# A change to a kernel

A Trainium2 kernel in raw Bass. Each change is traced through the code before it is run; then its result is given, and at the end why.

## The inputs

From the reference program:

~~~python
D_MODEL = 1024
BATCH = 1
SEQ = 512
DEPTH = 1
DEC_BATCH = 8
DEC_SEQ = 4
PAST_LEN = 2048
PAGE_SIZE = 128
SSD_HEADS = 8
SSD_HEAD_DIM = 64
SSD_INNER = SSD_HEADS * SSD_HEAD_DIM
SSD_GROUPS = 2
SSD_STATE = 128
SSD_CONV = 4
SSD_CHUNK = 128
CONV_DIM = SSD_INNER + 2 * SSD_GROUPS * SSD_STATE
ATT_HEADS = 8
ATT_HEAD_DIM = 64
ATT_INNER = ATT_HEADS * ATT_HEAD_DIM
IDX_HEADS = 8
IDX_DIM = 64
TOPK_MAX = 256
Q_BLOCK = 128
N_BUCKETS = 32
MAX_DISTANCE = 128
MEM_TOKENS = 256
MEM_HEADS = 4
MEM_HEAD_DIM = 128
MEM_INNER = MEM_HEADS * MEM_HEAD_DIM
PEER_HEADS = 8
PEER_KEYS = 128
PEER_EXPERTS = PEER_KEYS * PEER_KEYS
PEER_HALF = 128
PEER_QDIM = 2 * PEER_HALF
PEER_TOPK = 16
PEER_BLOCK = 128
MIX_WIDTH = SSD_INNER + ATT_INNER
IN_SPLITS = (SSD_INNER, CONV_DIM, SSD_HEADS, ATT_INNER, ATT_INNER, ATT_INNER, IDX_HEADS * IDX_DIM, IDX_DIM, IDX_HEADS)
IN_COLS = sum(IN_SPLITS)
ALPHA = (2.0 * DEPTH) ** 0.25
BETA = (8.0 * DEPTH) ** -0.25
LN_EPS = 1e-5
~~~

The reference program's inputs, by name, type and shape:

~~~text
x_prompt: float32 [1, 512, 1024]
mem_prompt: float32 [1, 256, 1024]
x_sample: float32 [8, 4, 1024]
cache_k: float32 [161, 128, 8, 64]
cache_v: float32 [161, 128, 8, 64]
cache_kidx: float32 [161, 128, 64]
cache_mem_k: float32 [8, 256, 4, 128]
cache_mem_v: float32 [8, 256, 4, 128]
state_ssm: float32 [8, 8, 64, 128]
state_conv: float32 [8, 3, 1024]
page_table: int32 [8, 16]
w_in: float32 [1024, 3664]
conv_w: float32 [4, 1024]
conv_b: float32 [1024]
dt_bias: float32 [8]
a_log: float32 [8]
d_skip: float32 [8]
ssd_norm_w: float32 [512]
rel_bias: float32 [32, 8]
w_out: float32 [1024, 1024]
ln1_g: float32 [1024]
ln1_b: float32 [1024]
w_cq: float32 [1024, 512]
w_ck: float32 [1024, 512]
w_cv: float32 [1024, 512]
w_co: float32 [512, 1024]
ln2_g: float32 [1024]
ln2_b: float32 [1024]
peer_wq: float32 [1024, 2048]
peer_subkeys: float32 [8, 2, 128, 128]
peer_u: float32 [16384, 1024]
peer_v: float32 [16384, 1024]
ln3_g: float32 [1024]
ln3_b: float32 [1024]
~~~

## The kernel

This version passes the check below. Parts that the changes do not touch are left out, as marked.

~~~python
import itertools
from contextlib import ExitStack
import numpy as np
import concourse.bass as bass
from concourse import mybir
F32 = mybir.dt.float32
F32R = mybir.dt.float32r
I32 = mybir.dt.int32
U32 = mybir.dt.uint32
ALU = mybir.AluOpType
ACT = mybir.ActivationFunctionType
AX_X = mybir.AxisListType.X
P = 128
D = 1024
KD = D // P
SEQ, NB, TS = 512, 8, 4
NS = NB * TS
NT = SEQ + NS
HALF = NT // 2
NTILE = SEQ // P + 1
STILE = NTILE - 1
H, HD = 8, 64
# ... lines 23 to 27 left out
KV_RING, KV_STEP = 12, 256
# ... lines 29 to 62 left out
    def __call__(self, ins, sem=None):
        sem = self.own if sem is None else sem
        self.count_up(ins, sem)
        self.eng.wait_ge(sem, self.count[id(sem)])
class Ctx:
    def __init__(self, nc, A):
        self.nc, self.A = nc, A
# ... lines 70 to 74 left out
    def keep(self, stack, name, shape, side="left"):
        return stack.enter_context(self.nc.sbuf_tensor(name, shape, F32, side=side))
    def sem(self, name, software_dma=False):
        s = self.nc.alloc_semaphore(name)
        if not software_dma:
            self.sems.append(s)
        return s
# ... lines 82 to 99 left out
STEPS_IN_FRONT = 8
NST = PAST // KV_STEP
# ... lines 102 to 122 left out
def kv_slot(c, n):
    return c.kv_first[:, n % KV_RING] if n % KV_RING < 4 else c.kv_rest[:, n % KV_RING - 4]
def load_unit(c, eng, n):
# ... lines 126 to 129 left out
    for j in range(pages):
        at = (g * (NB // 2) + b) * NPAGE + q * pages + j
        page = eng.value_load(c.ptab[0:1, at:at + 1], min_val=0, max_val=src.shape[0] - 1)
        eng.dma_start(kv_slot(c, n)[:, j * 512:(j + 1) * 512],
                      src[bass.ds(page, 1)].rearrange("a p n -> p (a n)")).then_inc(c.kv_in[n % KV_RING], 16)
def load_kidx(c, eng, first, end, arrived):
    for n in range(first, min(end, NB * NPAGE)):
        b, j = n // NPAGE, n % NPAGE
        half = slice(HD * (b % 2), HD * (b % 2) + HD)
        page = eng.value_load(c.ptab[0:1, n:n + 1], min_val=0, max_val=c.A["kidxT"].shape[0] - 1)
        eng.dma_start(c.kidx[half, b // 2, j * PAGE:(j + 1) * PAGE],
                      c.A["kidxT"][bass.ds(page, 1)].rearrange("a d n -> d (a n)")).then_inc(arrived, 16)
def unit(kind, i, b):
    return (kind * 2 * NST + i) * (NB // 2) + b
def arrived(c, n):
    return c.kv_in[n % KV_RING], 16 * (KV_STEP // PAGE) * (n // KV_RING + 1)
def steps_used(c, i):
    return (c.key["log_mm"], i + 1 + i // NST) if i < 2 * NST else (c.v_used, i - 2 * NST + 1)
def load_units(c, eng, parity, first, end):
    for n in range(first + parity, end, 2):
        eng.wait_ge(*steps_used(c, (n - KV_RING) // (NB // 2)))
        load_unit(c, eng, n)
def logit_bank(c, i):
    return c.bank[(2 if i < STEPS_IN_FRONT else 5) + (i + i // NST) % 2]
def key_step(c, i):
# ... lines 155 to 159 left out
    if m >= 2:
        pe.wait_ge(z["logit"], m - 1)
# ... lines 162 to 174 left out
    if q == NST - 1:
        m += 1
        dst = c.bank[(2 if i < STEPS_IN_FRONT else 5) + m % 2]
        pe.wait_ge(z["logit"], m - 1)
        nc.tensor.matmul(dst[:, 0:NS], c.RB.rearrange("k b h t -> k (b h t)"),
                         c.key_const["bucket_keys"][:, 512:PART], start=True, stop=False)
        for k in range(4):
            ins = nc.tensor.matmul(dst[:, 0:NS], c.Q[:, g, k].rearrange("p b h t -> p (b h t)"), c.kT[:, k, SEQ:NT],
                                   start=False, stop=k == 3)
        ins.then_inc(z["log_mm"], 1)
def key_logits(c, i):
# ... lines 186 to 190 left out
    if q < NST - 2:
        nc.scalar.activation(dst, src[:, 0:KV_STEP], ACT.Identity, bias=c.farb[:, 0:1]).then_inc(z["logit"], 1)
    else:
        nc.scalar.activation(dst, src[:, 0:KV_STEP], ACT.Copy).then_inc(z["logit"], 1)
    if q == NST - 1:
        m += 1
        act.wait_ge(z["log_mm"], m + 1)
        src = c.bank[(2 if i < STEPS_IN_FRONT else 5) + m % 2]
        nc.scalar.activation(c.LS[:, g, PAST:NKEY], src[:, 0:NS], ACT.Copy).then_inc(z["logit"], 1)
def stage_front(c):
    nc, A, bank = c.nc, c.A, c.bank
    RING = 3
    NROWS = (NB + 1) * (TS + 3)
    with ExitStack() as es:
        def sb(name, shape, dt=F32):
            return es.enter_context(nc.sbuf_tensor(name, shape, dt))
# ... lines 207 to 210 left out
        xT = sb("xT", [P, KD, NT])
        wblk = sb("wblk", [P, RING, KD, P])
        wrow = c.kidx[:].rearrange("p (i r) n -> p i (r n)", i=2).rearrange("p i (k n) -> p i k n", k=KD)
# ... lines 214 to 223 stand in the diff
        xsN, BN = c.key_room[:, 0:512], spare[:, 3712:3968]
        dtN, u, w2 = (spare[:, at:at + NTILE * H].rearrange("p (t h) -> p t h", t=NTILE) for at in (3968, 4008, 4048))
        aN = sb("aN", [P, NTILE, H])
        negA = sb("negA", [P, H])
        w1 = sb("sp_1", [P, NTILE, H])
        aexp = spare[:, 2176:3200].rearrange("p (h n) -> p h n", h=H)
# ... lines 230 to 242 stand in the diff
        ssmo = aexp[:, 0:4]
        stT = c.kqT[:].rearrange("p k n -> p (k n)")[:, 0:NB * 512].rearrange("p (b n) -> p b n", b=NB)
        xddm = stT[0:NS]
# ... lines 246 to 248 left out
        NKC, HB, HT = PAST // 512, NB // 2, H * TS
        qiS = xd[:, 0:HB * 2 * HT].rearrange("p (b two h t) -> p b two h t", b=HB, two=2, h=H)
        sel_const = xd[:, 256:256 + NSEL]
        w_mask = sel_const[:, 0:2 * NS].rearrange("p (g n) -> p g n", g=2)
        low_new, lowneg_new, t_sel = (sel_const[:, at:at + n] for at, n in ((2 * NS, NS), (3 * NS, NS), (4 * NS, TS)))
        Wsel = xd[:, 400:400 + 2 * NS].rearrange("p (g n) -> p g n", g=2)
        wx = xd[0:NS, 464:464 + HT].rearrange("p (h t) -> p h t", h=H)
        wv = xd[:, 496:498]
# ... lines 257 to 259 left out
        mvT = spent[:, 3072:3584].rearrange("p (i m) -> p i m", i=2)
        names = ("const", "conv_in", "wsmall_in", "state_conv_in", "mem_in", "stT_in", "stN_in", "bias_in", "filled",
                 "emptied", "pad", "crow_st", "mem_st", "bias_st")
        f = {n: c.sem("front_" + n, n in ("const", "crow_st", "mem_st")) for n in names}
# ... lines 264 to 270 stand in the diff
        names = ("dt_pre", "dt_e", "tr_mm", "a_ready", "cum_mm", "seg_pre", "decay", "ea_done",
                 "m_ready", "y_mm", "y_done", "rms_pre", "rms_sqrt", "yn_ready", "ynT_mm", "ynT_ev",
                 "xdd_ready", "st_mm", "h_ready", "ho_mm", "ho_ev", "ns_mm", "ns_ev", "eD_mm", "eD_done", "ctm",
                 "store")
# ... lines 275 to 288 left out
        for j in range(4):
            slots += [("k", j, 0), ("k", j, 1)] + ([("krow", j - 1)] if j else [])
        slots += [("krow", 3), ("krow", 4)]
        at = {name: g for g, name in enumerate(slots)}
        last_of = {b: max(g for n, g in at.items() if n[:2] == b) for b in blocks}
        def slot(name):
            return bank[6 + at[name] % 2]
        def by_head(ap, n, width=HD):
            return ap.unsqueeze(2).to_broadcast([n, H, width])
        with nc.Block() as block:
            @block.sync
            def _(sp):
# ... lines 301 to 309 left out
                sp.dma_start(wsmall[:], A["w_small"]).then_inc(f["wsmall_in"], 16)
# ... lines 311 to 331 left out
                sp.dma_start(c.bias_rows.rearrange("p (h m) -> h p m", h=H),
                             bias_row[:].unsqueeze(1).to_broadcast([H, P, 3 * P])).then_inc(f["bias_st"], 16)
# ... lines 334 to 341 left out
                    weights(i)
                load_kidx(c, sp, 0, 2 * NPAGE, c.ki_in)
                sp.wait_ge(s["ho_ev"], 1)
# ... lines 345 to 350 stand in the diff
                    load_kidx(c, sp, 6 * NPAGE + 8 * (i - 18), 6 * NPAGE + 8 * (i - 17), c.ki_in)
                sp.dma_start(c.key_packed, A["att_const"][:, KEY_AT:KEY_END]).then_inc(c.key["c_in"], 16)
                sp.dma_start(c.relbS, A["rel_bias_rows"]).then_inc(c.key["c_in"], 16)
                weights(22)
                sp.wait_ge(ix["idx_mm"], 2 * (NKC + 1))
                for n in range(4, KV_RING, 2):
# ... lines 357 to 360 left out
                load_unit(c, sp, 0)
                load_unit(c, sp, 2)
                weights(25)
# ... lines 364 to 370 stand in the diff
            @block.tensor
            def _(pe):
                def take(name):
                    if at[name] >= 2:
                        pe.wait_ge(f["emptied"], at[name] - 1)
                    return slot(name)
# ... lines 377 to 385 left out
                def small():
                    dst = [take(("small", q)) for q in range(2)]
                    pe.wait_ge(f["wsmall_in"], 16)
                    for k in range(KD):
                        pe.wait_ge(x_in[k], 16)
                        for q in range(2):
                            ins = nc.tensor.matmul(dst[q][0:NSMALL, 0:HALF], wsmall[:, k],
# ... lines 393 to 403 left out
                def wide_rows(kind, t):
# ... lines 405 to 407 left out
                    for k in range(KD):
# ... lines 409 to 411 left out
                        else:
                            ins = nc.tensor.matmul(dst[k % 4 * NS:(k % 4 + 1) * NS], xT[:, k, SEQ:NT], wrow[:, i, k],
# ... lines 414 to 419 left out
                def bias_rows():
# ... lines 421 to 448 left out
                def key_rows(j):
                    dst = take(("krow", j))
# ... lines 451 to 454 left out
                    else:
                        for i in range(4):
                            ins = nc.tensor.transpose(dst[0:NS, i * P:(i + 1) * P], c.kT[:, i, SEQ:NT], c.ident[:])
                    ins.then_inc(f["filled"], 1)
                def turn(t):
# ... lines 460 to 465 left out
                    ins.then_inc(s["tr_mm"], 1)
# ... lines 467 to 479 left out
                def outputs(t):
# ... lines 481 to 484 left out
                    for h in range(H):
                        ins = nc.tensor.matmul(bank[4][0:n, h * HD:(h + 1) * HD], M[0:n, h, 0:n],
                                               xd[0:n, h * HD:(h + 1) * HD], start=True, stop=True)
# ... lines 488 to 500 left out
                    if t < STILE:
                        pe.wait_ge(s["xdd_ready"], t + 1)
                        for g in range(2):
                            ins = nc.tensor.matmul(bank[1][:, g * 256:(g + 1) * 256], BN[:, g * P:(g + 1) * P],
                                                   xdd[:, g * 256:(g + 1) * 256], start=True, stop=True)
# ... lines 506 to 513 left out
                def new_states():
# ... lines 515 to 523 left out
                    ins.then_inc(s["eD_mm"], 1)
# ... lines 525 to 585 left out
                bias_rows()
# ... lines 587 to 660 left out
            def _(act):
                link = Link(act, a_own)
                def empty(name, pairs):
                    act.wait_ge(f["filled"], at[name] + 1)
                    for n, (dst, src) in enumerate(pairs):
                        ins = nc.scalar.activation(dst, src, ACT.Copy)
                    ins.then_inc(f["emptied"], 1)
                def conv_input(j):
                    src = slot(("x", j, 0))
                    empty(("x", j, 0), [(convin_p[:, j, 3:3 + HALF], src[:, 0:HALF])])
                    src, n = slot(("x", j, 1)), SEQ - HALF
                    empty(("x", j, 1), [(convin_s[:, j, 0:NB, 3:3 + TS],
# ... lines 673 to 675 left out
                def conv_output(k):
                    act.wait_ge(conv_done, 2 * (k + 1))
                    nc.scalar.activation(xbcT[k][:, 0:SEQ], acc[:, k % 2, 0:SEQ], ACT.Silu,
                                         bias=convb[:, k:k + 1]).then_inc(xbc_ready, 1)
                    nc.scalar.activation(xbcT[k][:, SEQ:NT], acc[:, k % 2, SEQ:NT], ACT.Silu,
                                         bias=convb[:, k:k + 1]).then_inc(xbc_ready, 1)
                def gate(t):
# ... lines 683 to 687 left out
                    nc.scalar.activation(z[0:n, t], slot(name)[0:n], ACT.Silu).then_inc(f["emptied"], 1)
                def value(t):
                    name = ("v", t) if t < STILE else ("vsum",)
                    empty(name, [(c.v[0:rows(t), t], slot(name)[0:rows(t)])])
                def partial(kind):
                    empty((kind, STILE), [(parts, slot((kind, STILE)))])
                def halves(kind, j, dst):
                    for q in range(2):
                        empty((kind, j, q), [(dst[:, q * HALF:(q + 1) * HALF], slot((kind, j, q))[:, 0:HALF])])
                def memory(j):
# ... lines 698 to 701 left out
                    empty(("mem", j), [(c.mkT[:, j] if j < MH else mvT[:, j % 2], slot(("mem", j))[:, 0:MEM])])
                def memory_rows(j):
                    dst = (mko if j < MH else c.mv)[:, :, (j % MH) * P:(j % MH + 1) * P]
                    empty(("memrow", j), [(dst, slot(("memrow", j))[:, 0:MEM].rearrange("p (m n) -> p m n", m=2))])
                def conv_rows(i):
# ... lines 707 to 715 stand in the diff
                    nc.scalar.activation(seg[0:n, :, 0:n], seg[0:n, :, 0:n], ACT.Exp).then_inc(s["decay"], 1)
                    nc.scalar.activation(ea[0:n, :], acum[0:n, :], ACT.Exp).then_inc(s["ea_done"], 1)
                    nc.scalar.activation(dte[0:n, :], dte[0:n, :], ACT.Exp).then_inc(s["ea_done"], 1)
# ... lines 719 to 729 left out
                def relus(t):
                    nk = (t + 1) * P
                    for h in range(H):
# ... lines 733 to 736 left out
                        nc.scalar.activation(relu[:, h % 2, 0:nk], bank[h % 2][:, 0:nk], ACT.Relu,
                                             scale=HD ** -0.5).then_inc(relu_done, 1)
                def sample_relus():
                    act.wait_ge(s["store"], 32)
                    for g in range(2):
                        for q in range(NKC + 1):
# ... lines 743 to 745 left out
                            nc.scalar.activation(part_scores[:, g, q * 512:q * 512 + w], bank[2 + n % 2][:, 0:w],
                                                 ACT.Relu, scale=HD ** -0.5).then_inc(ix["relu"], 1)
                def sample_past():
                    act.wait_ge(f["bias_st"], 16)
                    act.wait_ge(ix["sel_mm"], 1)
                    nc.scalar.activation(c.scores[:, 0:512], bank[4][:], ACT.Copy).then_inc(ix["past"], 1)
                for q in range(2):
                    empty(("small", q), [(c.kiT[0:NSMALL, q * HALF:(q + 1) * HALF],
                                          slot(("small", q))[0:NSMALL, 0:HALF])])
                act.wait_ge(f["state_conv_in"], 16)
                conv_input(0)
                src = slot(("smallrow",))
                empty(("smallrow",), [(c.small[:, 0:STILE], src[:, 0:STILE * NSMALL].rearrange("p (t n) -> p t n", t=STILE)),
# ... lines 759 to 767 left out
                empty(("bias",), [(bias_row[:], slot(("bias",))[0:H, 0:3 * P])])
# ... lines 769 to 798 left out
                act.wait_ge(s["eD_mm"], 1)
# ... lines 800 to 836 left out
            def _(dve):
# ... lines 838 to 893 left out
                for t in range(NTILE):
# ... lines 895 to 899 left out
                    dve.wait_ge(s["tr_mm"], t + 1)
# ... lines 901 to 953 left out
                link(V.tensor_copy(aexp64, by_head(aN[0:NS, STILE], NS)))
                for b in range(NB):
                    link(V.tensor_scalar(xddm[:, b], xdd[0:NS, :], c.bsel[:, b:b + 1], None, ALU.mult),
# ... lines 957 to 979 left out
                def sample_queries():
# ... lines 981 to 983 left out
                    for half in range(2):
                        for i in range(2):
                            lo = HD * i
                            src = (c.qiT[:, :, SEQ:NT] if i == half else c.swapped[:])[lo:lo + HD]
                            link(V.tensor_copy(qi[lo:lo + HD, i, half],
# ... lines 989 to 994 left out
                def sample_weights():
# ... lines 996 to 999 left out
                    dve.wait_ge(f["bias_st"], 16)
# ... lines 1001 to 1045 left out
            def _(pool):
# ... lines 1047 to 1051 left out
                pool.dma_start(c.kiT[HD:P], c.kiT[0:HD]).then_inc(c.ki_twice, 16)
# ... lines 1053 to 1060 left out
                pool.dma_start(A["kidx_p"].rearrange("(t p) n -> p t n", p=P),
                               c.small[:, 0:STILE, S_KI:S_KI + HD]).then_inc(store, 16)
                pool.dma_start(A["kidx_s"], c.small[0:NS, STILE, S_KI:S_KI + HD]).then_inc(store, 16)
# ... lines 1064 to 1067 left out
                pool.dma_start(A["v_p"].rearrange("(t p) n -> p t n", p=P), c.v[:, 0:STILE]).then_inc(store, 16)
                pool.dma_start(A["v_s"], c.v[0:NS, STILE]).then_inc(store, 16)
# ... lines 1070 to 1073 left out
                for lo in (0, HD):
                    pool.dma_start(c.swapped[lo:lo + HD], c.qiT[HD - lo:P - lo, :, SEQ:NT]).then_inc(c.swap_in, 16)
                pool.wait_ge(ix["idx_mm"], 2 * (NKC + 1))
                for n in range(5, KV_RING, 2):
                    load_unit(c, pool, n)
                pool.wait_ge(ix["sel_mm"], 1)
                for n in range(1, 4, 2):
                    load_unit(c, pool, n)
                load_units(c, pool, 1, KV_RING, KV_RING + 12)
                for j in range(5):
# ... lines 1084 to 1100 stand in the diff
    NTP = SEQ // P
    BW = 2 * P
    HT, HB = H * TS, NB // 2
    NKC = PAST // 512
    UP = KV_STEP // PAGE
    KF = STEPS_IN_FRONT
    stop_k = SAMPLE_K
# ... lines 1108 to 1114 stand in the diff
        mx, den, rden = sb("mx", [P, 2, H]), sb("den", [P, 2, H]), sb("rden", [P, H])
        o = sb("att", [P, 512])
        LS = c.LS
        scS, wk, vals = c.scores[:, 0:PART], c.left, c.vals
# ... lines 1119 to 1127 left out
        PTS = sb("PTS", [P, NPAGE + 1, P])
        low5, ngm, denS, rdenS = sb("mxS", [P, 2, NKC + 1]), *(sb(n, [P, 2]) for n in ("ngm", "denS", "rdenS"))
        Om = sb("OmS", [P, 2, 512])
# ... lines 1131 to 1137 stand in the diff
        z = {n: c.sem("dsas_" + n) for n in names}
        logit = c.key["logit"]
        v_used = c.v_used
        d_own = c.sem("att_dve")
        def slot(n):
            return kv_slot(c, n)
        NU = 4 * NST * HB
# ... lines 1145 to 1158 stand in the diff
                    n, half, nk = t * H + h, slice(HD * (h % 2), HD * (h % 2) + HD), (t + 1) * P
                    if n >= 2:
                        pe.wait_ge(s["logit"], t * H + h // 2 * 2)
                    nc.tensor.matmul(bank[h % 2][:, 0:nk], c.qT[half, h // 2, cols(t)],
                                     c.kT[half, h // 2, 0:nk], start=True, stop=True).then_inc(s["qk_mm"], 1)
                def attend(t, between):
                    def turn(h):
                        n = t * H + h
                        pe.wait_ge(s["exp"], n + 1)
                        if n >= 2:
                            pe.wait_ge(s["pt"], n - 1)
                        for k in range(t + 1):
                            ins = nc.tensor.transpose(bank[2 + h % 2][:, k * P:(k + 1) * P],
                                                      E[:, h % 2, k * P:(k + 1) * P], c.ident[:])
                        ins.then_inc(s["tr_mm"], 1)
                    def pv(h):
                        pe.wait_ge(s["pt"], t * H + h + 1)
                        for k in range(t + 1):
                            ins = nc.tensor.matmul(bank[4][:, h * HD:(h + 1) * HD], PT[:, h % 2, k],
                                                   c.v[:, k, h * HD:(h + 1) * HD], start=k == 0, stop=k == t)
                        ins.then_inc(s["pv_mm"], 1)
                    if t:
                        qk(t, 0)
                        qk(t, 1)
                        for step, i in between.get(-1, ()):
                            step(i)
                        pe.wait_ge(s["attT"], t)
                        pe.wait_ge(z["masked"], NKC + 1)
                    for pair in range(4):
                        turn(2 * pair)
                        if pair < 3:
                            qk(t, 2 * pair + 2)
                            qk(t, 2 * pair + 3)
                        turn(2 * pair + 1)
                        pv(2 * pair)
                        pv(2 * pair + 1)
                        for step, i in between.get(pair, ()):
                            step(i)
                def turn_out(t):
                    pe.wait_ge(s["att"], t + 1)
                    pe.wait_ge(s["pt"], (t + 1) * H)
                    for k in range(4):
                        ins = nc.tensor.transpose(bank[2][:, k * P:(k + 1) * P], o[:, k * P:(k + 1) * P], c.ident[:])
                    ins.then_inc(s["attT_mm"], 1)
# ... lines 1203 to 1208 left out
                def sample_masks(g):
                    pe.wait_ge(z["mask"], 1)
                    pe.wait_ge(logit, (g + 1) * (NST + 1))
                    if g == 0:
                        pe.wait_ge(s["pt"], H)
                    else:
                        pe.wait_ge(z["pt"], 5)
# ... lines 1216 to 1223 left out
                def sample_turn(g):
                    pe.wait_ge(z["exp"], g + 1)
                    pe.wait_ge(z["masked"], (g + 1) * (NKC + 1))
                    pe.wait_ge(logit, 2 * (NST + 1))
                    for q in range(5):
                        if 5 * g + q >= 2:
                            pe.wait_ge(z["pt"], 5 * g + q - 1)
# ... lines 1231 to 1234 left out
                        ins.then_inc(z["tr_mm"], 1)
                def v_step(i):
                    g, q = i // NST, i % NST
                    if q == 0:
                        pe.wait_ge(z["pt"], 5 * (g + 1))
                    for b in range(HB):
                        pe.wait_ge(*arrived(c, unit(1, i, b)))
                    for j in range(UP):
                        for b in range(HB):
                            ins = nc.tensor.matmul(bank[7 - g][b * HT:(b + 1) * HT, :],
                                                   PTS[:, q * UP + j, b * HT:(b + 1) * HT],
                                                   slot(unit(1, i, b))[:, j * 512:(j + 1) * 512],
                                                   start=q == 0 and j == 0, stop=False)
                    ins.then_inc(v_used, 1)
                    if q == NST - 1:
                        nc.tensor.matmul(bank[7 - g][:], PTS[0:NS, NPAGE], c.v[0:NS, STILE],
                                         start=False, stop=True).then_inc(z["pv_mm"], 1)
# ... lines 1252 to 1262 left out
                attend(0, {0: ((k_step, 9),), 1: ((k_step, 10),), 2: ((k_step, 11),), 3: ((k_step, 12),)})
# ... lines 1264 to 1269 left out
                attend(1, {-1: ((sample_turn, 0),), 0: ((v_step, 0),), 1: ((v_step, 1),), 2: ((v_step, 2),),
                           3: ((v_step, 3), (sample_masks, 1))})
                turn_out(1)
                attend(2, {-1: ((v_step, 4),), 0: ((v_step, 5), (v_step, 6)), 1: ((v_step, 7), (sample_turn, 1)),
                           2: ((v_step, 8),), 3: ((v_step, 9),)})
                turn_out(2)
                attend(3, {-1: ((v_step, 10),), 0: ((v_step, 11),), 1: ((v_step, 12),), 2: ((v_step, 13),)})
# ... lines 1277 to 1282 left out
            def _(act):
                def attend(t, between={}):
                    nk = (t + 1) * P
                    def exp(h):
                        n = t * H + h
                        act.wait_ge(s["logit"], n + 1)
                        if n >= 2:
                            act.wait_ge(s["tr_mm"], n - 1)
                        nc.scalar.activation(E[:, h % 2, 0:nk], L[:, h % 2, 0:nk], ACT.Exp, scale=-1.0,
                                             bias=mx[:, t % 2, h:h + 1],
                                             accum_out=den[:, t % 2, h:h + 1]).then_inc(s["exp"], 1)
                    def spread(h):
                        n = t * H + h
                        act.wait_ge(s["tr_mm"], n + 1)
                        if n >= 2:
                            act.wait_ge(s["pv_mm"], n - 1)
                        nc.scalar.activation(PT[:, h % 2, 0:t + 1], bank[2 + h % 2][:, 0:nk].rearrange(
                            "p (k q) -> p k q", q=P), ACT.Copy).then_inc(s["pt"], 1)
                    if t >= 2:
                        act.wait_ge(s["att"], t - 1)
                    for pair in range(4):
                        exp(2 * pair)
                        exp(2 * pair + 1)
                        if pair == 0:
                            for step, i in between.get(-1, ()):
                                step(i)
                        spread(2 * pair)
                        spread(2 * pair + 1)
                        for step, i in between.get(pair, ()):
                            step(i)
                def turn_out(t):
                    act.wait_ge(s["attT_mm"], t + 1)
                    nc.scalar.activation(c.mixedT[:, 4:8, cols(t)], bank[2][:].rearrange("p (k q) -> p k q", k=4),
                                         ACT.Copy).then_inc(s["attT"], 1)
                def logits(i):
                    key_logits(c, i)
                def sample_exp(g):
                    act.wait_ge(z["max"], g + 1)
                    nc.scalar.activation(LS[:, g], LS[:, g], ACT.Exp, scale=-1.0, bias=ngm[:, g:g + 1],
                                         accum_out=denS[:, g:g + 1]).then_inc(z["exp"], 1)
                def sample_turn(g):
                    if g:
                        act.wait_ge(z["pv_mm"], g)
                    for q in range(5):
                        n = 5 * g + q
                        act.wait_ge(z["tr_mm"], n + 1)
                        if q < 4:
                            nc.scalar.activation(PTS[:, 4 * q:4 * q + 4],
                                                 bank[5 + n % 2][:].rearrange("p (k r) -> p k r", k=4),
                                                 ACT.Copy).then_inc(z["pt"], 1)
                        else:
                            nc.scalar.activation(PTS[0:NS, NPAGE], bank[5 + n % 2][0:NS, 0:P],
                                                 ACT.Copy).then_inc(z["pt"], 1)
# ... lines 1336 to 1342 left out
                attend(0, {0: ((logits, 9),), 1: ((logits, 10),), 2: ((logits, 11),), 3: ((logits, 12),)})
# ... lines 1344 to 1347 left out
                attend(1, {-1: ((sample_turn, 0),)})
                sample_exp(1)
                turn_out(1)
                attend(2, {1: ((sample_turn, 1),)})
                turn_out(2)
                attend(3)
# ... lines 1354 to 1357 left out
            def _(dve):
                V = nc.vector
                link = Link(dve, d_own)
                def last_rounds(first, end):
                    pick_rounds(c, link, c.sc_last[:], STILE - 1, first, end)
                def attend(t, after={}):
                    nk = (t + 1) * P
                    far = max(0, nk - BW)
                    for h in range(H):
                        n = t * H + h
                        dve.wait_ge(s["qk_mm"], n + 1)
                        if n >= 2:
                            dve.wait_ge(s["exp"], n - 1)
                        ps, l = bank[h % 2], L[:, h % 2]
                        a = VEC["bias_far"][0] + h
                        if far:
                            link(V.tensor_scalar(l[:, 0:far], ps[:, 0:far], HD ** -0.5, c.vecs[:, a:a + 1],
                                                 ALU.mult, ALU.add))
                        link(V.scalar_tensor_tensor(l[:, far:nk], ps[:, far:nk], HD ** -0.5,
                                                    T[:, h, BW - (nk - far):BW], ALU.mult, ALU.add))
                        link(V.tensor_tensor_reduce(out=by_tile(l[:, 0:nk]), in0=by_tile(l[:, 0:nk]),
                                                    in1=mask_of(c, t), scale=-1.0, scalar=3e38, op0=ALU.add,
                                                    op1=ALU.min, accum_out=mx[:, t % 2, h:h + 1]), s["logit"])
                        if h in after:
                            step, *args = after[h]
                            step(*args)
                def scale_out(t):
                    dve.wait_ge(s["exp"], (t + 1) * H)
                    link(V.reciprocal(rden[:], den[:, t % 2]))
                    dve.wait_ge(s["pv_mm"], (t + 1) * H)
                    if t:
                        dve.wait_ge(s["attT_mm"], t)
                    link(V.tensor_tensor(o[:].rearrange("p (h d) -> p h d", h=H),
                                         bank[4][:].rearrange("p (h d) -> p h d", h=H),
                                         rden[:].unsqueeze(2).to_broadcast([P, H, HD]), ALU.mult), s["att"])
# ... lines 1393 to 1421 left out
                def mask_logits(g):
# ... lines 1423 to 1431 left out
                def sample_out(g):
                    dve.wait_ge(z["exp"], g + 1)
                    link(V.reciprocal(rdenS[:, g:g + 1], denS[:, g:g + 1]))
                    dve.wait_ge(z["pv_mm"], g + 1)
                    link(V.scalar_tensor_tensor(Om[:, g], bank[7 - g][:], rdenS[:, g:g + 1], omask,
                                                ALU.mult, ALU.mult), z["om"])
# ... lines 1438 to 1454 stand in the diff
                sample_out(0)
                sample_out(1)
def layer_norm(c, link, r, mv, n, gb, out, pre, sqrt_done, count, done):
# ... lines 1458 to 1468 left out
def stage_mix_memory(c):
    nc, A, bank = c.nc, c.A, c.bank
    mkT, mv_ = c.mkT, c.mv
    last = NTILE - 1
    with ExitStack() as es:
        def sb(name, shape, dt=F32):
            return es.enter_context(nc.sbuf_tensor(name, shape, dt))
# ... lines 1476 to 1495 left out
        names = ("gb", "wcq", "wco", "mix", "res1", "pre1", "sqrt1", "h1", "q_mm", "q_ev", "qm", "log_mm", "max", "exp",
                 "prob", "trp_mm", "pt", "o_mm", "oT", "co_mm", "res2", "pre2", "sqrt2", "h2", "tr_mm", "tr", "mk_in",
# ... lines 1498 to 1504 left out
        with nc.Block() as block:
            @block.sync
            def _(sp):
                def rows_in(i):
                    src = A["x_rows"][i * P:(i + 1) * P] if i < last else A["x_rows"][SEQ:NT]
# ... lines 1510 to 1534 left out
            def _(pe):
# ... lines 1536 to 1559 left out
                def transpose_h(i, done):
# ... lines 1561 to 1567 left out
                    ins.then_inc(s["tr_mm"], 1)
# ... lines 1569 to 1582 left out
                def queries_sample(transposed):
                    pe.wait_ge(s["tr"], transposed)
                    pe.wait_ge(s["q_ev"], last)
                    for k in range(KD):
                        ins = nc.tensor.matmul(bank[1][k % 4 * NS:(k % 4 + 1) * NS, :], c.hT[:, k, SEQ:NT], wcq[:, k],
# ... lines 1588 to 1603 left out
                def logits(i):
                    if i < last:
                        pe.wait_ge(s["q_ev"], i + 1)
                    if i:
                        pe.wait_ge(s["pt"], i)
# ... lines 1609 to 1630 left out
                def transpose_sample():
                    pe.wait_ge(s["exp"], NTILE)
# ... lines 1633 to 1636 left out
                def outs_sample():
                    pe.wait_ge(s["pt"], NTILE)
# ... lines 1639 to 1655 left out
                def outs(i):
                    n = rows(i)
                    pe.wait_ge(s["pt"], i + 1)
# ... lines 1659 to 1721 left out
            def _(act):
# ... lines 1723 to 1730 left out
                def store_hT(i):
                    n = rows(i)
                    act.wait_ge(s["tr_mm"], next(used))
# ... lines 1734 to 1744 left out
                def exps(i):
# ... lines 1746 to 1749 left out
                    if i == last:
                        nc.scalar.activation(Pm[:, i % 2, 0], bank[6][:, 0:MEM], ACT.Exp, bias=mx[:, i % 2, 0:1],
                                             scale=SCALE, accum_out=den[:, i % 2, 0:1]).then_inc(s["exp"], 1)
# ... lines 1753 to 1760 left out
                    ins.then_inc(s["exp"], 1)
                def weights(i):
# ... lines 1763 to 1769 left out
                    ins.then_inc(s["pt"], 1)
# ... lines 1771 to 1782 left out
                def weights_sample():
# ... lines 1784 to 1789 left out
                    ins.then_inc(s["pt"], 1)
# ... lines 1791 to 1837 left out
            def _(dve):
# ... lines 1839 to 1866 left out
                def probs(i):
                    n, Pt = rows(i), Pm[:, i % 2]
                    dve.wait_ge(s["exp"], i + 1)
# ... lines 1870 to 1897 left out
                dve.wait_ge(s["exp"], NTILE)
# ... lines 1899 to 1952 left out
class RouteBuffers:
    def __init__(self, c, stack):
        def sb(name, shape, dt=F32):
            return stack.enter_context(c.nc.sbuf_tensor(name, shape, dt))
# ... lines 1957 to 1970 left out
    nc, A, bank = c.nc, c.A, c.bank
    NJ = 2 * PH
    RING = WQ_RING
    S, hH, hL = c.S, c.hH, c.hL
# ... lines 1975 to 2091 left out
U_STEP = 4
# ... lines 2093 to 2129 left out
def stage_activate(c):
    nc, A, bank = c.nc, c.A, c.bank
    S, hH, hL = c.S, c.hH, c.hL
    with ExitStack() as es:
        def sb(name, shape, dt=F32):
            return es.enter_context(nc.sbuf_tensor(name, shape, dt))
# ... lines 2136 to 2216 left out
        with nc.Block() as block:
# ... lines 2218 to 2326 left out
            def _(dve):
# ... lines 2328 to 2396 left out
                def route(p, st, i):
                    if p == 0:
                        slot = st * U_STEP + i
# ... lines 2400 to 2451 left out
def stage_experts(c):
    nc, A, bank = c.nc, c.A, c.bank
    with ExitStack() as es:
        def sb(name, shape, dt=F32):
            return es.enter_context(nc.sbuf_tensor(name, shape, dt))
# ... lines 2457 to 2487 left out
        with nc.Block() as block:
            @block.sync
            def _(sp):
# ... lines 2491 to 2494 left out
                def body(r, b):
# ... lines 2496 to 2499 left out
                    sp.dma_start(G[p], A["gates"][g] if r is None else
                                 A["gates"][bass.ds(g, 1)].rearrange("a p n -> p (a n)")).then_inc(G_in[p], 16)
# ... lines 2502 to 2512 left out
                for i, t in enumerate(FINAL):
# ... lines 2514 to 2518 left out
                    sp.dma_start(dst, out[0:rows(t), t]).then_inc(fin["store"], 16)
                sp.wait_ge(fin["store"], 16 * NTILE)
# ... lines 2521 to 2579 left out
            def _(dve):
# ... lines 2581 to 2614 left out
                def body(r, b):
                    g, p = at(r, 2, b), b % 2
                    first = r is None and b == 0
                    for j in range(GS):
# ... lines 2619 to 2625 left out
                        if j == (GS - 1 if first else 0):
                            V.tensor_copy(wnow[:, p], gws[:, g * GR:(g + 1) * GR] if r is None else
                                          gws[:, bass.ds(g * GR, GR)]).then_inc(w_taken, 1)
# ... lines 2629 to 2701 left out
def build(nc, A, upto=99, dump=None):
    c = Ctx(nc, A)
    with c.stack, ExitStack() as right:
        c.ident = c.keep(c.stack, "ident", [P, P])
        c.iota = c.keep(c.stack, "iota", [P, P])
        c.tri = c.keep(c.stack, "tri", [P, P])
        c.low = c.keep(c.stack, "low", [P, P])
        c.lowneg = c.keep(c.stack, "lowneg", [P, P])
        c.ones = c.keep(c.stack, "ones", [P, P])
        c.triS = c.keep(c.stack, "triS", [NS, NS])
        c.lowS = c.keep(c.stack, "lowS", [NS, NS])
        c.lowSneg = c.keep(c.stack, "lowSneg", [NS, NS])
        c.onesS = c.keep(c.stack, "onesS", [NS, NS])
        c.bsel = c.keep(c.stack, "bsel", [NS, NB])
        c.bcol = c.keep(c.stack, "bcol", [P, NB, NS])
        c.vecs = c.keep(c.stack, "vecs", [P, NVEC])
        c.fold = c.keep(c.stack, "fold", [P, NS])
# ... lines 2719 to 2721 left out
        c.mkT, c.mv = c.keep(memory, "mkT", [P, MH, MEM]), c.keep(memory, "mv_rows", [P, 2, 512])
        with ExitStack() as mid:
            c.mixedT = c.keep(mid, "mixedT", [P, KD, NT])
            with ExitStack() as att:
                c.qT = c.keep(att, "qT", [P, 4, NT])
                c.kqT = c.keep(att, "kqT", [P, 8, NT])
                c.kT, c.qiT = c.kqT[:, 0:4], c.kqT[:, 4:8]
                c.kiT = c.keep(att, "kiT", [P, NT])
                c.v = c.keep(att, "v", [P, NTILE, 512])
                c.small = c.keep(att, "small", [P, NTILE, NSMALL])
# ... lines 2732 to 2734 left out
                c.swapped = c.keep(att, "qi_swapped", [P, 4, NS])
                c.bias_rows = nc.dram_tensor("bias_rows", [P, H * 3 * P], F32, kind="Internal").ap()
                c.ptab = att.enter_context(nc.sbuf_tensor("ptab", [1, NB * NPAGE], I32))
                c.sc_last = c.keep(att, "scores_last", [P, SEQ])
                c.max8 = c.keep(att, "max8", [P, 8])
                c.scores = c.keep(att, "scores_sample", [P, 6 * P])
                listed = c.qiT.rearrange("p k n -> p (k n)")
                c.left, c.vals = listed[:, 0:PART], listed[:, PART:PART + SAMPLE_K]
                c.room = c.keep(att, "room", [P, KD * (SEQ + 3) + KD * (NB + 1) * (TS + 3)])
                c.kidx = c.keep(att, "kidx", [P, NB // 2, PAST], "right")
                c.kv_first = c.room[:, 0:4 * 1024].rearrange("p (s n) -> p s n", s=4)
                c.kv_rest = c.kidx[:].rearrange("p r n -> p (r n)").rearrange("p (s n) -> p s n", s=KV_RING - 4)
                c.LS = c.keep(att, "logitsS", [P, 2, NKEY])[:]
                c.Q = c.keep(att, "Qblk", [P, 2, 4, NB // 2, H, TS])[:]
                c.key_room = c.keep(att, "key_room", [P, 1024])[:]
# ... lines 2750 to 2753 left out
                        c.key_const[name] = c.key_packed[:, at:at + n]
                        at += n
                c.RB = c.key_room[:, 640:768].rearrange("k (b h t) -> k b h t", b=NB // 2, h=H)
# ... lines 2757 to 2762 stand in the diff
            if dump and upto <= 4:
                return dump(c)
            c.reset_semaphores()
            c.h = c.keep(right, "h", [P, NTILE, D], "right")
            hTs = right.enter_context(ExitStack())
            c.hT = c.keep(hTs, "hT", [P, KD, NT], "right")
            c.G = c.keep(hTs, "Gtile", [P, KD * D], "right")
# ... lines 2770 to 2773 left out
        c.res0, c.resS = c.keep(c.stack, "res_first", [P, 3, PH * TOPK]), c.keep(c.stack, "res_sample", [P, 3, 2 * TOPK])
        c.ids, c.dot = c.stack.enter_context(nc.sbuf_tensor("gather_ids", [P, NG, GR], U32)), c.keep(c.stack, "dots", [P, NG, GR])
# ... lines 2776 to 2778 left out
        c.S = c.keep(c.stack, "S", [P, STILE - 1, 2 * PH * NKEYS])
        c.acts = c.keep(c.stack, "acts", [P, RA, ND])
# ... lines 2781 to 2785 left out
        with ExitStack() as routed:
# ... lines 2787 to 2789 left out
            c.S0_last = c.hT[:].rearrange("p k n -> p (k n)")[:, KD * NT - 2 * NKEYS:KD * NT]
            c.ug = c.keep(routed, "u_gather", [P, RG, D])
            c.ug_in = [c.sem(f"ug_in{i}", True) for i in range(RG)]
            c.u = c.keep(routed, "u_raw", [P, RAW, KD, P])
# ... lines 2794 to 2797 left out
def shape_constants():
# ... lines 2799 to 2839 left out
    k["head_mask"] = (HD ** -0.5 * (np.arange(H)[None, None, :] == 2 * np.arange(4)[None, :, None]
                                    + (np.arange(P) // HD)[:, None, None])).astype(f)
    k["out_mask"] = np.tile((hh[:, None] == (np.arange(512) // HD)[None, :]).astype(f), (half, 1))
# ... lines 2843 to 2851 left out
def layouts(x):
# ... lines 2853 to 2861 left out
    out = {
        "xT": chunks(c(xr.T)),
# ... lines 2864 to 2866 left out
        "w_small": chunks(np.concatenate([cut(OFF_KI, HD), cut(OFF_DT, H), cut(OFF_WI, H)], 1)),
# ... lines 2868 to 2871 left out
        "conv_b": x["conv_b"].reshape(KD, P).T,
# ... lines 2873 to 2884 left out
        "memT": chunks(c(x["mem_prompt"][0].T)),
# ... lines 2886 to 2896 left out
OUTPUTS = {
    "y_p": (SEQ, D), "y_s": (NS, D), "k_p": (SEQ, 512), "v_p": (SEQ, 512), "kidx_p": (SEQ, HD),
# ... lines 2899 to 2911 left out
    arrays, A = {}, {}
    for name, a in layouts({k: np.asarray(v) for k, v in inputs.items()}).items():
        arrays[f"in_{name}"] = a
        A[name] = nc.dram_tensor(f"in_{name}", a.shape, mybir.dt.from_np(a.dtype), kind="ExternalInput").ap()
    for name, shape in OUTPUTS.items():
        A[name] = nc.dram_tensor(f"out_{name}", shape, F32, kind="ExternalOutput").ap()
# ... lines 2918 to 2922 left out
~~~

## The check

Each version is built for the chip and then run in the instruction-level simulator with its race detector on. The run must end, and the outputs must be finite and agree with the reference within bounds. A version can fail by a data race, a semaphore race, a deadlock, NaN or inf, wrong values, a read of memory that it has not written, or a refusal by the build. The simulator fills memory that was never written with NaN and refuses most reads of bytes that still belong to an earlier tile.

## Change 1, to the kernel above

~~~diff
--- before.py
+++ after.py
@@ -214,10 +214,9 @@
         wsmall = sb("wsmall", [P, KD, NSMALL])
         relb, onehot, bias_row = sb("relb", [NBUCKET, H]), c.scores[0:NBUCKET, 0:3 * P], c.scores[0:H, 3 * P:6 * P]
         convw, convb = sb("convw", [P, KD, 4]), sb("convb", [P, KD])
-        segM = sb("seg_decay", [P, 2, H, P])
+        segM = c.T_room[:].rearrange("p (a h n) -> p a h n", a=2, h=H)
         seg, M = segM[:, 0], segM[:, 1]
-        acc = segM[:].rearrange("p a h n -> p (a h n)")[:, 0:2 * NT].rearrange("p (a n) -> p a n", a=2)
-        krow = segM[:].rearrange("p a h n -> p (a h n)")[:, 0:3 * 512].rearrange("p (i n) -> p i n", i=3)
+        acc = segM.rearrange("p a h n -> p (a h n)")[:, 0:2 * NT].rearrange("p (a n) -> p a n", a=2)
         spare = c.LS.rearrange("p g n -> p (g n)")
         bcT = spare[:, 0:4 * NT].rearrange("p (k n) -> p k n", k=4)
         xbcT = [c.mixedT[:, 4 + k] for k in range(4)] + [bcT[:, k] for k in range(4)]
@@ -230,13 +229,14 @@
         Sm = sb("Smask", [P, 2, P])
         acum, last_, dte, ea, edl = (sb(n, [P, H]) for n in ("acum", "alast", "dte", "ea", "edl"))
         xd, xdd = sb("xd", [P, 512]), sb("xdd", [P, 512])
+        krow = [xdd[:], wsmall[:].rearrange("p k n -> p (k n)")[:, 0:512]]
         yt = c.Q.rearrange("p g k b h t -> p (g k b h t)").rearrange("p (a n) -> p a n", a=2)
         y, t1 = yt[:, 0], yt[:, 1]
         crow = z[0:NROWS, 3:5].rearrange("p a n -> p (a n)")
         hT = c.key_room[:, 512:1024]
         rms = sb("rms", [P, 4])
         CTm = spare[:, 3200:3712].rearrange("p (g b n) -> p g b n", g=2, b=NB)
-        aexp64 = segM[:].rearrange("p a h n -> p (a h n)")[0:NS, 0:H * HD].rearrange("p (h d) -> p h d", h=H)
+        aexp64 = segM.rearrange("p a h n -> p (a h n)")[0:NS, 0:H * HD].rearrange("p (h d) -> p h d", h=H)
         relu, wi = z[:, 0:2], w1[:, 0]
         score = [z[:, 2], z[:, 3], z[:, 2], c.sc_last[:]]
         eD = sb("eD", [P, 4, NB])
@@ -264,7 +264,7 @@
         x_in = [c.sem(f"x_in{k}") for k in range(KD)]
         blk_in = [c.sem(f"wblk_in{i}") for i in range(RING)]
         row_in = [c.sem(f"wrow_in{i}") for i in range(2)]
-        store, k_store = c.sem("front_store", True), [c.sem(f"krow_store{i}", True) for i in range(3)]
+        store, k_store = c.sem("front_store", True), c.k_store
         conv_done, xbc_ready = c.sem("conv_done"), c.sem("xbc_ready")
         idx_mm, relu_done, relu_used = c.sem("idx_mm"), c.sem("relu_done"), c.sem("relu_used")
         d_own, a_own = c.sem("ssd_dve"), c.sem("ssd_act")
@@ -345,6 +345,10 @@
                 sp.dma_start(A["ssm_p"].rearrange("(k p) n -> p k n", p=P), ssmo[:]).then_inc(s["store"], 16)
                 sp.wait_ge(s["ns_ev"], NB)
                 sp.dma_start(A["ssm_s"].rearrange("b (k p) n -> p b k n", p=P), stN).then_inc(s["store"], 16)
+                sp.wait_ge(f["bias_st"], 16)
+                sp.wait_ge(s["eD_mm"], 1)
+                skew = bass.AP(c.bias_rows.tensor, P - 1, [[H * 3 * P - 1, P], [3 * P, H], [1, 2 * P]])
+                sp.dma_start(c.T_room[:].rearrange("p (h m) -> p h m", h=H), skew).then_inc(c.T_in, 16)
                 load_kidx(c, sp, 6 * NPAGE, 6 * NPAGE + 8, c.ki_in)
                 for i in range(19, 22):
                     weights(i)
@@ -364,7 +368,7 @@
                 weights(26)
                 load_units(c, sp, 0, KV_RING, KV_RING + 12)
                 weights(27)
-                load_units(c, sp, 0, KV_RING + 12, KV_RING + 4 * STEPS_IN_FRONT)
+                load_units(c, sp, 0, KV_RING + 12, KV_RING + 4 * STEPS_IN_FRONT - 4)
                 sp.wait_ge(f["bias_st"], 16)
                 sp.wait_ge(c.ki_in, 16 * KIDX_SP * NPAGE)
                 sp.wait_ge(s["store"], 32)
@@ -707,9 +711,9 @@
                     empty(("crow", i), [(crow[:, i * 512:(i + 1) * 512], slot(("crow", i))[0:NROWS])])
                 def key_rows(j):
                     n = P if j < 4 else NS
-                    if j >= 3:
-                        act.wait_ge(k_store[j % 3], 16 * (j // 3))
-                    empty(("krow", j), [(krow[0:n, j % 3], slot(("krow", j))[0:n])])
+                    if j >= 2:
+                        act.wait_ge(k_store[j % 2], 16 * (j // 2))
+                    empty(("krow", j), [(krow[j % 2][0:n], slot(("krow", j))[0:n])])
                 def decay(t):
                     n = rows(t)
                     act.wait_ge(s["seg_pre"], t + 1)
@@ -1084,17 +1088,14 @@
                     pool.wait_ge(f["emptied"], at[("krow", j)] + 1)
                     if j < 4:
                         pool.dma_start(A["k_p"].rearrange("(t p) n -> p t n", p=P)[:, :, j * P:(j + 1) * P],
-                                       krow[:, j % 3].rearrange("p (t n) -> p t n", t=STILE)).then_inc(k_store[j % 3], 16)
+                                       krow[j % 2].rearrange("p (t n) -> p t n", t=STILE)).then_inc(k_store[j % 2], 16)
                     else:
-                        pool.dma_start(A["k_s"], krow[0:NS, j % 3]).then_inc(k_store[j % 3], 16)
+                        pool.dma_start(A["k_s"], krow[j % 2][0:NS]).then_inc(k_store[j % 2], 16)
                     if j < 2:
                         load_units(c, pool, 1, KV_RING + 12 + 8 * j, KV_RING + 20 + 8 * j)
-                load_units(c, pool, 1, KV_RING + 28, KV_RING + 4 * STEPS_IN_FRONT)
                 pool.wait_ge(c.swap_in, 32)
                 pool.wait_ge(f["mem_st"], 32)
                 pool.wait_ge(store, 64)
-                for i in range(3):
-                    pool.wait_ge(k_store[i], 16 * len(range(i, 5, 3)))
                 pool.wait_ge(c.ki_in_pool, 16 * (NB - KIDX_SP) * NPAGE)
 def stage_attention(c):
     nc, A, bank = c.nc, c.A, c.bank
@@ -1108,7 +1109,7 @@
     with ExitStack() as es:
         def sb(name, shape, dt=F32):
             return es.enter_context(nc.sbuf_tensor(name, shape, dt))
-        T = sb("Tbias", [P, H, BW])
+        T = c.T_room[:].rearrange("p (h m) -> p h m", h=H)
         L = sb("logits", [P, 2, SEQ])
         E = sb("probs", [P, 2, SEQ])
         PT = sb("probsT", [P, 2, NTP, P])
@@ -1131,7 +1132,7 @@
         spare = PTS[0:NS].rearrange("p k n -> p (k n)").rearrange("p (m n) -> p m n", n=P)
         vs, Ma, Mb = (spare[:, lo:hi].rearrange("p a n -> p (a n)").rearrange("p (i n) -> p i n", n=stop_k)
                       for lo, hi in ((0, 6), (6, 10), (10, 14)))
-        names = ("T_in", "qk_mm", "logit", "exp", "tr_mm", "pt", "pv_mm", "att", "attT_mm", "attT")
+        names = ("qk_mm", "logit", "exp", "tr_mm", "pt", "pv_mm", "att", "attT_mm", "attT")
         s = {n: c.sem("dsap_" + n) for n in names}
         names = ("c_in", "cnt", "lim_mm", "mask", "mask_mm",
                  "masked", "max", "exp", "tr_mm", "pt", "pv_mm", "om", "ot_mm", "ot")
@@ -1145,14 +1146,14 @@
         with nc.Block() as block:
             @block.sync
             def _(sp):
-                load_units(c, sp, 0, KV_RING + 4 * KF, KV_RING + 4 * KF + 4)
+                load_units(c, sp, 0, KV_RING + 4 * KF - 4, KV_RING + 4 * KF + 4)
                 sp.dma_start(packed[:], A["att_const"][:, KEY_END:]).then_inc(z["c_in"], 16)
-                skew = bass.AP(c.bias_rows.tensor, P - 1, [[H * 3 * P - 1, P], [3 * P, H], [1, BW]])
-                sp.dma_start(T[:], skew).then_inc(s["T_in"], 16)
                 load_units(c, sp, 0, KV_RING + 4 * KF + 4, NU)
             @block.gpsimd
             def _(pool):
-                load_units(c, pool, 1, KV_RING + 4 * KF, NU)
+                load_units(c, pool, 1, KV_RING + 4 * KF - 4, NU)
+                for i in range(2):
+                    pool.wait_ge(c.k_store[i], 16 * len(range(i, 5, 2)))
             @block.tensor
             def _(pe):
                 def qk(t, h):
@@ -1438,17 +1439,16 @@
                 def rounds(first, end):
                     sample_rounds(c, link, first, end)
                 F = ROUNDS_IN_FRONT
-                dve.wait_ge(s["T_in"], 16)
+                dve.wait_ge(c.T_in, 16)
                 attend(0, {1: (rounds, F, F + 3), 3: (rounds, F + 3, stop_k // 8)})
                 sample_threshold()
                 scale_out(0)
                 sample_mask()
                 mask_logits(0)
-                attend(1, {7: (mask_logits, 1)})
+                attend(1, {1: (last_rounds, 0, 1), 3: (last_rounds, 1, 2), 5: (last_rounds, 2, 3), 7: (mask_logits, 1)})
                 scale_out(1)
-                attend(2, {1: (last_rounds, 0, 2), 3: (last_rounds, 2, 4), 5: (last_rounds, 4, 6)})
+                attend(2, {h: (last_rounds, 3 + 13 * h // 8, 3 + 13 * (h + 1) // 8) for h in range(H)})
                 scale_out(2)
-                last_rounds(6, 16)
                 attend(3)
                 scale_out(3)
                 dve.wait_ge(z["c_in"], 16)
@@ -2757,6 +2757,8 @@
                 c.relbS, c.farb = c.key_room[:, 768:776], c.key_room[:, 776:777]
                 c.key = {n: c.sem("key_" + n) for n in ("c_in", "rb", "far_mm", "farb", "qblk", "log_mm", "logit")}
                 c.v_used = c.sem("v_used")
+                c.T_room, c.T_in = c.keep(att, "Tbias", [P, H * 2 * P]), c.sem("bias_tile_in")
+                c.k_store = [c.sem(f"krow_store{i}", True) for i in range(2)]
                 c.kv_in = [c.sem(f"kv_in{i}", i % 2 == 1) for i in range(KV_RING)]
                 stage_front(c)
                 stage_attention(c)
~~~

### Trace

1. The hunks in order.
 - segM becomes a view of c.T_room, and acc and aexp64 follow. The old krow is dropped.
 - krow is now two 512-column buffers, xdd and the first part of wsmall.
 - k_store is now c.k_store, two semaphores.
 - sp in the front loads the skewed bias into T_room under c.T_in, and its unit loads end at 40 instead of 44.
 - ACT key_rows and the pool stores use j % 2. Pool loses the front load of 40..43 and the front k_store waits.
 - In attention, T is the T_room view, T_in is c.T_in, loads start at 40, and pool waits for k_store last.
 - DVE redistributes last_rounds.
 - build allocates T_room, T_in and k_store.

2. Space and shapes. Old segM was 2·8·128·4 = 8192 bytes in the front, and old T was 8·256·4 = 8192 in attention. T_room is 8192 in both, so neither sum grows. It is entered on `att` before stage_front, so both stages see one address. The view (a h n) = 2·8·128 = 2048 and the view (h m) = 8·256 = 2048 match. acc needs 2·544 = 1088 columns and aexp64 needs 512. For krow[1], NSMALL = 64+8+8 = 80, so wsmall has 640 columns and 0:512 fits.

3. Does the skew DMA overwrite something live in T_room? sp passes `sp.wait_ge(s["eD_mm"], 1)` first. The front users are acc (convolution), seg and M (per tile), and aexp64. aexp64 is written by DVE after the `for t in range(NTILE)` loop and shares the address of seg, which is the first half of segM. It could only be written in the passing kernel once the last decay was consumed. M, the second half, is read by PE `outputs(t)`, whose matmuls precede new_states on the in-order matmul stream if the calls stand in tile order; the call lines are left out. new_states raises eD_mm on its last matmul. The Trainium skill's TensorE page states that MATMULs start and complete in program order, so this increment also covers the earlier reads. The old krow, also in segM, was written by ACT after `act.wait_ge(s["eD_mm"], 1)`, the same line of demarcation.

4. Is bias_rows ready to be read? One sp DMA writes it and increments bias_st by 16, and the new code waits for 16. The DMA page says that only the full count means the data has landed, and 16 is full here. The largest index is 127 + 127·3071 + 7·384 + 255 = 393087, below 128·3072 = 393216. The source is [128, 8, 256] and so is the destination. DVE reads T only after `dve.wait_ge(c.T_in, 16)`; T_in has one incrementer.

5. Could the added sp waits hang? eD_mm comes from PE new_states, and sp has already waited for ns_ev = 8, which DVE raises after waiting for eD_done, so after eD_mm. bias_st is an earlier DMA on sp itself. Neither depends on anything sp issues later.

6. krow[0] = xdd: is it still read when ACT writes krow 0? The late readers are the PE state matmuls and the DVE loop writing `xddm[:, b]` from xdd. In the slot order, krow 0 follows blocks k0 and k1. The last weights (22 to 27) are issued by sp after `sp.wait_ge(s["ns_ev"], NB)`. All eight new states need all xddm, so the chain is DVE xddm, PE, ns_ev, sp weights, PE k, filled, ACT. xddm lies in kqT, which k itself overwrites, so that order is needed by k too. Printed later views (qiS, sel_const, Wsel, wx, wv) are in xd, not xdd.

7. krow[1] = wsmall: its printed reader is PE small(), near the beginning. krow 1 is written after blocks k2, by way of filled from the same in-order PE. Nothing printed reuses wsmall.

8. Buffer reuse counts. j=2 waits k_store[0] ≥ 16 (store 0), j=3 waits k_store[1] ≥ 16 (store 1), j=4 waits k_store[0] ≥ 32 (stores 0 and 2). Store 4 cannot have been issued yet, since it waits for emptied of krow 4. The two DMAs on k_store[0] do not mix: store 2 follows krow 2, which followed the full 16. The final counts are 48 and 32, equal to 16·3 and 16·2.

9. Can the shorter ring lock ACT against pool? Before store 1, pool loads up to unit 31, needing step (31−12)//4 = 4, log_mm ≥ 5. Before store 2 it loads up to 39: step 6, log_mm ≥ 7. PE step 6 waits logit ≥ 5. So ACT krow 4 now needs five key_logits done earlier, where formerly store 1 sufficed, needing logit ≥ 3. krow 2 needs store 0 (log_mm ≥ 3, logit ≥ 1). The ACT and PE order of key_logits against key_rows is in lines left out, so this is open; no printed line shows a cycle.

10. Moved unit loads. Front steps 0 to 7 use units 0..31, and loads reach 39. Units 40..43 feed step 10, loaded at the head of the attention block after step 7 (log_mm ≥ 8), already finished in front. Even by sp and odd by pool are kept. No unit is dropped or doubled: front 24..39, attention 40 upward.

11. Removed waits: pool's explicit waits for the krow stores at the end of its front section are gone, while xdd and wsmall are freed there. Does an attention tile lie on them? In front, xT (17408) and wblk (12288) lie below wsmall, so wsmall begins at 29696 or more past the base. xdd begins about 6 KiB further, past wsmall 2560, Sm 1024, xd 2048 and small ones. z, with five 512-column rows, is also defined before its use, perhaps in lines 207 to 210, which would add 10240. Attention's printed tiles are L, E, PT (4096 each), o 2048, PTS 8704, Om 4096 and small ones, about 27.5 KiB or 28000 bytes. Lines 1119 to 1127 add an unseen amount (packed among them). Printed tiles end below wsmall, so no overlap is shown. Pool waits for both semaphores before attention ends, which covers later stages.

12. DVE rounds. attend(1) runs 0–1, 1–2, 2–3. In attend(2), h=0 gives 3..4, h=1 gives 4..6, h=7 gives 14..16. The ranges are contiguous from 0 to 16 and complete before attend(3) reads mask_of(c, 3). Sample rounds end in attend(0), so they are not interleaved with last_rounds. All of them are linked on DVE, and the steps add no cross-engine wait in the printed text.

13. Weighing. Two places remain open: the ACT order behind step 9 (deadlock) and the address overlap of step 11. Neither follows from the printed lines. The riskiest new access is the skew DMA into T_room, closed by `sp.wait_ge(s["eD_mm"], 1)`. The forecast is that the version passes, with a race on the freed krow buffers as the likeliest alternative.

Verdict before the run: it passes the check (chance of passing: 67 in 100).

### Result

The version passed the check. It also gave the right result on a Trainium2 chip.

## Why change 1 passed

A near version failed with a data race:

~~~text
RaceCondition: Single-core race (core 0)
WRITE(xd) without proper synchronization with prior op READ(xd) which is DVE instruction #422, but this WRITE is only synchronized with DVE instructions through #408.
Prior Instruction I-4193 : DVE TensorTensor wait:S[sidx_sel_mm]>=1 out=[dt.float32@scores_sample_set+74240:[[768, 32], [1, 32]]] in=[dt.float32@psum_set+395776:[[4096, 32], [1, 32]], dt.float32@xd_set+49472:[[512, 32], [1, 32]]] op=AluOpType.mult  update:S[ssd_dve]++1
[cut]
~~~

From that version to this one (the hunks that bear on the fault; 3 others are left out):

~~~diff
--- before.py
+++ after.py
@@ -230,5 +230,5 @@
         acum, last_, dte, ea, edl = (sb(n, [P, H]) for n in ("acum", "alast", "dte", "ea", "edl"))
         xd, xdd = sb("xd", [P, 512]), sb("xdd", [P, 512])
-        krow = [xd[:], xdd[:], wsmall[:].rearrange("p k n -> p (k n)")[:, 0:512]]
+        krow = [xdd[:], wsmall[:].rearrange("p k n -> p (k n)")[:, 0:512]]
         yt = c.Q.rearrange("p g k b h t -> p (g k b h t)").rearrange("p (a n) -> p a n", a=2)
         y, t1 = yt[:, 0], yt[:, 1]
@@ -712,7 +712,7 @@
                 def key_rows(j):
                     n = P if j < 4 else NS
-                    if j >= 3:
-                        act.wait_ge(k_store[j % 3], 16 * (j // 3))
-                    empty(("krow", j), [(krow[j % 3][0:n], slot(("krow", j))[0:n])])
+                    if j >= 2:
+                        act.wait_ge(k_store[j % 2], 16 * (j // 2))
+                    empty(("krow", j), [(krow[j % 2][0:n], slot(("krow", j))[0:n])])
                 def decay(t):
                     n = rows(t)
~~~

It could most easily have broken where the key rows are staged. They left segM, which is now the bias tile's room, for memory that the front stage was already using. `krow = [xdd[:], wsmall[:].rearrange("p k n -> p (k n)")[:, 0:512]]` keeps this right: the late sample views `qiS`, `sel_const`, `Wsel`, `wx` and `wv` all lie in xd, and none is printed in xdd or wsmall.

The near version put `xd[:]` first in that list, so `krow[j % 3]` sent rows 0 and 3 there. Its message names a WRITE(xd) against a DVE TensorTensor that reads 32 columns of xd on 32 partitions after `sidx_sel_mm`; likely one of the selection constants. The writer is cut off; likely it is ACT in `key_rows`. That write was ordered after DVE #408, while the read is #422. ACT's printed waits are `filled` for that slot and, from row 3, a store; neither waits for that DVE read.

The rule is in the code and the message: a staging buffer may be taken only when the writer is ordered after the old contents' last reader. With xd out, two buffers remain, and rows 2, 3 and 4 wait for 16, 16 and 32, which are stores 0, 1, and 0 with 2.

The trace in hindsight. The forecast was right. Step 6 decided it, with "are in xd, not xdd", though step 13 ranked the skew load as riskier.

Step 11 is false in "about 27.5 KiB or 28000 bytes": the six large tiles make 27136 bytes and the printed small ones 224, so 27360; still below 29696. The counts of steps 4, 8, 9, 10 and 12 recount correctly.

Left-out lines carry step 3 ("raises eD_mm on its last matmul" and the place of the old krow write), step 6 (which weights feed k) and step 9.

The pass removes the deadlock doubt of step 9 and, for the simulator's race detector, the overlap doubt of step 11; for the chip it shows only one right result.

To carry over. When a staging buffer is moved onto an older tile, list every later view of that tile, constants and small operands included, and check that the new writer waits for the last reader of each.
